# A change to a kernel

A Trainium2 kernel in raw Bass. Each change is traced through the code before it is run; then its result is given, and at the end why.

## The inputs

From the reference program:

~~~python
D_MODEL = 1024
BATCH = 1
SEQ = 256
DEPTH = 1
CHUNK = 64
RET_HEADS = 4
RET_DK = 128
RET_DV = 256
RET_QK_WIDTH = RET_HEADS * RET_DK
RET_V_WIDTH = RET_HEADS * RET_DV
LRU_WIDTH = 1024
LRU_BLOCKS = 4
LRU_BLOCK = LRU_WIDTH // LRU_BLOCKS
LRU_CONV = 4
LRU_C = 8.0
LRU_MIN_RAD = 0.9
LRU_MAX_RAD = 0.999
D_FF = 3 * D_MODEL
FFN_CONV = 3
ROPE_BASE = 10000.0
RMS_EPS = 1e-6
GN_EPS = 1e-6
IN_SIZES = (RET_QK_WIDTH, RET_QK_WIDTH, RET_V_WIDTH, RET_V_WIDTH,
            LRU_WIDTH, LRU_WIDTH, D_MODEL, D_MODEL)
D_IN = sum(IN_SIZES)
SPLIT_POINTS = tuple(sum(IN_SIZES[:i + 1]) for i in range(len(IN_SIZES) - 1))
DEPTH_2 = 2
D_MIX = D_MODEL
GLA_HEADS = 4
GLA_DV = 64
GLA_DK = GLA_DV // 2
GLA_GATE_RANK = 16
GLA_TAU = 16.0
GLA_CHUNK = 64
CONV_CH = D_MIX // 4
CONV_WIDTH = 31
SWA_Q_HEADS = 8
SWA_KV_HEADS = 2
SWA_HEAD_DIM = 64
SWA_WINDOW = 128
SWA_BLOCK = 128
D_FF_2 = 2816
LN_EPS = 1e-5
_drawn_inputs = setup_inputs
def setup_inputs(seed=0):
    out = dict(first_inputs(seed))
    for name, value in second_inputs(seed + 1).items():
        if name != "x":
            out[name + "_2"] = value
    return out
def setup_inputs(seed=0):
    import zlib
    import numpy as np
    out = dict(_drawn_inputs(seed))
    spreads = {}
    factors = {'merge_gate_b': 8.0,
     'ret_gn_w': 4.042,
     'lru_b_r': 52.164,
     'lru_b_i': 29.375,
     'ffn_conv_b': 2.881,
     'conv_ln_b_2': 3.617,
     'lru_conv_b': 3.187,
     'norm2_w': 2.786}
    for name, (base, spread) in spreads.items():
        noise = np.random.default_rng([zlib.crc32(name.encode()), seed]).standard_normal(out[name].shape)
        drawn = base * np.exp(spread * noise) if base else spread * noise
        out[name] = __import__('jax').numpy.asarray(drawn.astype(out[name].dtype))
    for name, factor in factors.items():
        out[name] = (out[name] * factor).astype(out[name].dtype)
    return out
~~~

## The kernel

This version passes the check below. Parts that the changes do not touch are left out, as marked.

~~~python
from contextlib import ExitStack
import numpy as np
import concourse.bass as bass
from concourse import mybir
F32 = mybir.dt.float32
F32R = mybir.dt.float32r
I32 = mybir.dt.int32
U8 = mybir.dt.uint8
ACT = mybir.ActivationFunctionType
ALU = mybir.AluOpType
AX = mybir.AxisListType.X
P = 128
T = 256
TT = T // P
D = 1024
KT = D // P
UC = 256
FT = UC // P
NS = 3
# ... lines 20 to 22 left out
LAYERS = 2
# ... lines 24 to 27 left out
LEV = 8
# ... lines 29 to 42 left out
UL_MIX = NF2 + 12
UL_WOUT = UL_MIX + 9
UL_UP_B = UL_WOUT + 4
UL = UL_UP_B + NF2 + 12
TOTAL_UNITS = U1_END + LAYERS * UL
QUERY_UNITS = [U1_END + UL * l + UL_MIX + 6 + n for l in range(LAYERS) for n in range(2)]
# ... lines 49 to 76 left out
    both, last = units[:-HELD], units[-HELD:]
    return [(c, t) for c in both for t in range(TT)] + [(c, t) for t in range(TT) for c in last]
def head_passes(units):
    first, both = units[:HELD], units[HELD:]
# ... lines 81 to 90 left out
        c += UL_UP_B
        order += head_passes(range(c, c + NF2)) + tail_passes(range(c + NF2, c + NF2 + 12))
    done = {key: n + 1 for n, key in enumerate(order)}
    return done, {c: max(done.get((c, t), 0) for t in range(TT)) for c in range(TOTAL_UNITS)}
DONE, USED = pass_counts()
(N_LRU, N_IN, N_UP1, N_F, N_L) = (-2, -1, 0, 1, 2)
# ... lines 97 to 102 stand in the diff
        return 2 + t
    return 4 + 4 * (i - 1) + t + 2 * (not post)
VCOL = 128
V1 = {"norm1": 0, "gate_b": 8, "gn": 24, "lconv_w": 32, "lconv_b": 64, "b_r": 72, "b_i": 80, "lam": 88,
      "norm2": 96, "norm_f": 104}
V1B = {"fconv_w": 0, "fconv_b": 72}
VL = {"norm": 0, "conv_w": 48, "conv_b": 110, "ln_g": 112, "ln_b": 114, "gla_g": 116}
def tables():
    t = {}
    a = np.arange(P)
    t["ident"] = np.eye(P)
# ... lines 114 to 119 left out
    half = (a[:, None] // 64 * 64 + np.arange(64)[None, :])
# ... lines 121 to 123 left out
        after = (a[:, None] > mid[None, :]) & (a[:, None] <= a[None, :])
        before = (a[:, None] > a[None, :]) & (a[:, None] <= mid[None, :])
# ... lines 126 to 139 left out
    names, at, parts = {}, 0, []
# ... lines 141 to 146 left out
COLS, TABLE, MASKS = tables()
NKEEP = COLS["alibi"][1]
NFIRST = COLS["lev"][0]
def after(eng, s, n, e=0):
# ... lines 151 to 154 left out
def build(nc, io, out):
    with ExitStack() as ctx:
        def sb(name, shape, dt=F32, scope=ctx):
            return scope.enter_context(nc.sbuf_tensor(name, shape, dt))
        def sem(name):
            return ctx.enter_context(nc.semaphore(name))
        x_t = sb("x_t", [P, TT, D])
        hn = sb("hn", [P, KT, T])
        sq = sb("sq", [P, KT, T])
        a_pair = sb("a_pair", [P, 2 * KT * T + 128], F32R)
        bs = ExitStack()
        b_pair = sb("b_pair", [P, 2 * KT * T + 128], F32R, scope=bs)
        bs.close()
        diag = sb("diag", [P, 32, P])
        b_rest = sb("b_rest", [P, 128])
        def operand_pair(space, at):
            both = space[:, at:at + 2 * KT * T].rearrange("p (s k n) -> p s k n", s=2, k=KT)
            return both[:, 0], both[:, 1]
        def a_tiles(stage):
            return operand_pair(a_pair, A_AT[stage])
# ... lines 175 to 180 stand in the diff
        keep = sb("keep", [P, NKEEP])
        def const(name):
            return keep[:, COLS[name][0]:COLS[name][1]]
        ident, means, headsel = const("ident"), const("means"), const("headsel")
        masks = sb("masks", [P, LEV - 1, 64], U8)
        vecs = sb("vecs", [P, 4, VCOL])
        var2, rstd2 = sb("var2", [P, 2]), sb("rstd2", [P, 2])
# ... lines 188 to 191 left out
        rb = sb("rb", [P, T])
# ... lines 193 to 196 left out
        sink_row = sb("sink_row", [1, LAYERS * 16])
        sinks = sb("sinks", [P, LAYERS, 16])
        glr_t = sb("glr_t", [32, T])
        w2aug = sb("w2aug", [17, LAYERS, P])
# ... lines 201 to 203 left out
        cos2, sin2 = sb("cos2", [P, T], scope=m1), sb("sin2", [P, T], scope=m1)
# ... lines 205 to 212 left out
        qk_raw, qk_sw, qk_rot = e_xl[:, :, 0:T], e2, e3
# ... lines 214 to 219 left out
        masks_f32 = e7[:, 0:2, :].rearrange("p k n -> p (k n)")[:, 0:(LEV - 1) * 64]
        pos_i, ang_t, ang = e4[:, 0, :].bitcast(I32), e5, e6
# ... lines 222 to 246 left out
        qe = sq[:, :, :].rearrange("p (t a) (b i) -> p t (a b) i", t=TT, b=2)
# ... lines 248 to 251 left out
        stream = [ctx.enter_context(nc.psum_tensor(f"stream{n}", [P, 512], F32)) for n in range(3)]
        psm = ctx.enter_context(nc.psum_tensor("psm", [P, 4, 512], F32))
        ps7 = ctx.enter_context(nc.psum_tensor("ps7", [P, 512], F32))
        raw_loaded = [sem(f"raw_loaded{s}") for s in range(NS)]
        w_hi_ready, w_split, w_half_split, unit_used = (sem(n) for n in (
            "w_hi_ready", "w_split", "w_half_split", "unit_used"))
# ... lines 258 to 268 stand in the diff
            "gain_loaded", "x_added", "y_squared", "x_squared", "xt_full", "pair_gated", "ht_full"))
        var8_ready, rstd8_ready = sem("var8_ready"), sem("rstd8_ready")
        op_ready, op_hi_ready, op_split = sem("op_ready"), sem("op_hi_ready"), sem("op_split")
# ... lines 272 to 279 stand in the diff
            "ez_ready", "lev_ready", "e_ready", "qe_ready", "ke_ready", "zeroed", "gate_ready"))
        half_done, pv_full, pt_full, pt_free = (sem(n) for n in ("half_done", "pv_full", "pt_full", "pt_free"))
        conv_full, centred, centred_var, conv_rstd = (sem(n) for n in (
            "conv_full", "centred", "centred_var", "conv_rstd"))
        near_done, og_sq, yc_ready, yc_sq, silu_in, silu_th, glu_th, gr_th = (sem(n) for n in (
            "near_done", "og_sq", "yc_ready", "yc_sq", "silu_in", "silu_th", "glu_th", "gr_th"))
        up_ready, diag_loaded, dve_tap, tap_product, pool_tap, pe_taps, gla_full, gla_free, ss_ready, ss_exp, p_ready = (sem(n) for n in (
            "up_ready", "diag_loaded", "dve_tap", "tap_product", "pool_tap", "pe_taps", "gla_full", "gla_free", "ss_ready", "ss_exp", "p_ready"))
        N_SMALL, N_LATE = 3, 3
# ... lines 289 to 304 left out
        def up_bank(g, t):
            return (stream[0], stream[1], stream[2], ps7)[2 * (g % 2) + t]
        def h_bank(g):
            return psm[:, 1 + 2 * (g % 2), :]
        def x_count(i, t, h):
            return 4 * i + 2 * t + h + 1
        def pair2(bank):
            return bank.rearrange("p (a b) -> p a b", a=2)
        block = ctx.enter_context(nc.Block())
        @block.sync
        def _(sp):
            def fill(c, halves):
                s = c % NS
                if c >= NS:
# ... lines 319 to 326 stand in the diff
                if i > N_F:
                    sp.wait_ge(x_ready, x_count(i - 1, 1, 1))
                sp.dma_start(gain[:, :], row.broadcast_to([P, D])).then_inc(gain_loaded, 16)
            def wide_up(first, second):
                return lambda r: [(wide(r)[:, :, 0:UC], first), (wide(r)[:, :, UC:2 * UC], second)]
            def wide_plain(src, n=4):
                return lambda r: [(wide(r)[:, 0:n // 2, :], src[:, 0:n // 2, :]), (wide(r)[:, n // 2:n, :], src[:, n // 2:n, :])]
            def plain(src, n=KT):
                return lambda r: [(r[:, 0:4, :], src[:, 0:4, :]), (r[:, 4:n, :], src[:, 4:n, :])]
            def pair(first, second):
                return lambda r: [(r[:, :, 0:P], first), (r[:, :, P:UC], second)]
# ... lines 338 to 347 stand in the diff
                if m == 0:
                    for n in range(2):
                        for k in range(0, KT, 4):
                            fill(c, wide_plain(w_in[:, k:k + 4, at + 512 * n:at + 512 * n + 512]))
                            c += 1
            for name in ("lru_w_r", "lru_w_i"):
                fill(c, plain(io[name][0].rearrange("b (k p) n -> p (b k) n", p=P)))
                c += 1
            for i in range(8):
                fill(c, plain(w_in[:, :, 5120 + UC * i:5120 + UC * i + UC]))
# ... lines 358 to 378 left out
            def ffn(c, l, f, i):
                g_rows, u_rows = rows(io["ffn_w_gate_2"][l, f]), rows(io["ffn_w_up_2"][l, f])
                for j in range(NF2):
# ... lines 382 to 385 left out
                    if f == 0 and j in (12, 14, 16, 18):
                        n = 4 * (j - 12)
                        sp.wait_ge(unit_used, USED[c - UL + UL_WOUT + 3 if l else U1_UP - 1])
                        sp.dma_start(diag[:, n:n + 8, :], io["conv_diag"][:, l, n:n + 8, :]).then_inc(diag_loaded, 16)
                down(c + NF2, io["ffn_w_down_2"][l, f], NF2)
            for l in range(LAYERS):
# ... lines 392 to 407 left out
                sp.wait_ge(psm_full, PSM_1 + PSM_L * l + PSM_CROSS + 1)
                load_gain(io["norm_g_2"][l, 3:4, :], N_L + 3 * l + 1)
                ffn(c0 + UL_UP_B, l, 1, N_L + 3 * l + 2)
            for t in range(TT):
                for h in range(2):
                    sp.wait_ge(x_ready, x_count(NORMS - 1, t, h))
                    sp.dma_start(out[0, t * P:t * P + P, 512 * h:512 * h + 512], halve(x_t, t, h)).then_inc(out_stored, 16)
            sp.wait_ge(out_stored, 4 * 16)
        @block.gpsimd
        def _(pool):
            done = {"root": 0, "head": 0}
            nc.gpsimd.memset(mhalf[:, :], -0.5).then_inc(pool_init, 1)
            nc.gpsimd.memset(one[:, :], 1.0).then_inc(pool_init, 1)
            nc.gpsimd.memset(ones_row[:, :], 1.0).then_inc(pool_init, 1)
            nc.gpsimd.memset(glr_t[:, :], 1.0).then_inc(pool_init, 1)
            pool.wait_ge(pool_init, 4)
            def inverse_root(to, of, n):
                done["root"] += 1
                pool.wait_ge(var_ready, done["root"])
# ... lines 427 to 433 stand in the diff
                for at in [0, 1] * post + [2, 3] * pre:
                    inverse_root(rs4[:, at:at + 1], var4[:, at:at + 1], 1)
                    if up is not None and at < 2:
                        half_lo(up + 1 + at)
            def power_heads(n):
                done["head"] += 1
                pool.wait_ge(var8_ready, done["head"])
                nc.gpsimd.tensor_tensor(rstd8[:, 0:n], var8[:, 0:n], mhalf[:, 0:1].broadcast_to([P, n]),
                                        ALU.pow).then_inc(rstd8_ready, 1)
            inverse_root(rstd2[:, :], var2[:, :], 2)
            pool.wait_ge(o_sq, 1)
            halves = sq[:, :, :].rearrange("p (h d) n -> p h d n", d=2)
# ... lines 446 to 449 left out
            for l in range(LAYERS):
                tile_roots(True, True)
                g_mix = G1_END + GL * l
                pool.wait_ge(group_evac, g_mix + 2)
                nc.gpsimd.memset(s_gla[:, :, :, 0:64], 0.0).then_inc(zeroed, 1)
                nc.gpsimd.memset(up[:, :, 0:TAPS - 1], 0.0).then_inc(zeroed, 1)
                for t in range(TT):
                    pool.wait_ge(group_evac, g_mix + 3)
# ... lines 458 to 479 left out
        def _(act):
            a_hi, _ = a_tiles(N_IN)
# ... lines 482 to 484 left out
                    act.wait_ge(y_squared, count["y"])
                if count["x"]:
                    act.wait_ge(x_squared, count["x"])
            def link(ins):
                count["chain"] += 1
# ... lines 490 to 496 stand in the diff
                s = c % NS
                act.wait_ge(raw_loaded[s], loads(c))
                if c >= NS:
                    act.wait_ge(unit_used, USED[c - NS])
                n = 16 if c in GATE_UNITS else UC
                nc.scalar.activation(w_hi[s][:, :, 0:n], raw[s][:, :, 0:n], ACT.Copy).then_inc(w_hi_ready, 1)
            def norm_hi():
                for k in range(KT):
                    count["normed"] += 1
                    act.wait_ge(normed, count["normed"])
                    nc.scalar.activation(a_hi[:, k, :], hn[:, k, :], ACT.Copy).then_inc(a_hi_ready, 1)
            def y_square(c, t, n, scale, ready=None):
# ... lines 509 to 525 left out
            def turned_hi(i, t, group, col):
                a_hi, _ = a_tiles(i)
                for q, (bank, ks) in enumerate(xt_parts(t)):
                    act.wait_ge(xt_full, xt_count(i, t, q))
                    for n, k in enumerate(ks):
                        ins = nc.scalar.activation(a_hi[:, k, t * P:t * P + P], bank[:, n * P:n * P + P], ACT.Identity,
                                                   scale=vecs[:, group, col + k:col + k + 1])
                    ins.then_inc(a_hi_ready, 1)
            def operand_hi(dst, src, ready, used=0):
                act.wait_ge(*ready)
                if used:
                    act.wait_ge(unit_used, USED[used - 1])
# ... lines 538 to 564 stand in the diff
            act.wait_ge(ang_ready, 1)
            nc.scalar.activation(sin2[:, :], ang[:, 0, :], ACT.Sin, scale=const("sgn")).then_inc(trig_ready, 1)
            act.wait_ge(ang_ready, 2)
            nc.scalar.activation(cos2[:, :], ang[:, 1, :], ACT.Sin).then_inc(trig_ready, 1)
            for u in range(4, 12):
                hi(u + 2)
                if u == 8:
                    act.wait_ge(lam_arg, 1)
                    nc.scalar.activation(sp_t[:, 1, :], sp_t[:, 0, :], ACT.Exp, scale=-1.0).then_inc(lam_exp, 1)
            act.wait_ge(group_evac, 12)
            act.wait_ge(rot_done, 1)
            for k in range(KT):
                nc.scalar.activation(xc[:, k, :], xl[:, k, 3:3 + T], ACT.Identity,
                                     bias=vecs[:, 0, V1["lconv_b"] + k:V1["lconv_b"] + k + 1],
                                     scale=vecs[:, 0, V1["lconv_w"] + 24 + k:V1["lconv_w"] + 25 + k]).then_inc(lru_conv0, 1)
# ... lines 580 to 583 left out
            nc.scalar.activation(sq[:, :, :], o_ret[:, :, :], ACT.Square).then_inc(o_sq, 1)
            for n in range(4):
# ... lines 586 to 588 left out
                nc.scalar.activation(g_ret[:, 2 * n:2 * n + 2, :], pair2(stream[u % 3][:, :]), ACT.Tanh,
                                     scale=0.5).then_inc(act_gate, 1)
            act.wait_ge(group_evac, 16)
            nc.scalar.activation(gel[:, :, :], y_lru[:, :, :], ACT.Square).then_inc(ge_sq, 1)
            for n in range(8):
# ... lines 594 to 601 left out
                for f in range(2):
                    k = 2 * (n % 4) + f
                    col = 8 * (n // 4) + k
                    nc.scalar.activation(dst[:, k, :], stream[g % 3][:, f * T:f * T + T], ACT.Tanh,
                                         bias=half_b[:, col:col + 1], scale=0.5).then_inc(act_gate, 1)
            act.wait_ge(group_evac, G1_RG + 4)
            nc.scalar.activation(a_lru[:, :, :], la, ACT.Exp).then_inc(lru_act, 1)
            nc.scalar.activation(la, la, ACT.Tanh).then_inc(lru_act, 1)
            for n in range(8):
# ... lines 611 to 616 left out
                for f in range(2):
                    k = 2 * (n % 4) + f
                    col = 16 + 8 * (n // 4) + k
                    nc.scalar.activation(dst[:, k, :], stream[g % 3][:, f * T:f * T + T], ACT.Tanh,
                                         bias=half_b[:, col:col + 1], scale=0.5).then_inc(act_gate, 1)
                if n == 0:
                    act.wait_ge(ge_cube, 1)
                    nc.scalar.activation(gel[:, :, :], gel[:, :, :], ACT.Tanh, scale=SQ2PI * GELU_C).then_inc(ge_th, 1)
                    operand_hi(b_tiles(B_RETO)[0], o_ret[:, :, :], op(2), U1_GATES)
                    act.wait_ge(lru_act, 1)
                    nc.scalar.activation(a_sq[:, :, :], a_lru[:, :, :], ACT.Square).then_inc(lru_act, 1)
# ... lines 628 to 648 left out
            def hidden_hi(j):
                act.wait_ge(group_evac, G1_UP + j + 1)
                nc.scalar.activation(h_hi[:, j, :], hb[:, j % 3, :], ACT.Copy).then_inc(h_hi_ready, 1)
            def gelu_tanh(j):
                act.wait_ge(cube_ready, j + 1)
                nc.scalar.activation(th[:, j % 3, :], cub[:, j % 3, :], ACT.Tanh, scale=SQ2PI * GELU_C).then_inc(th_ready, 1)
            for j in range(NF1):
                act.wait_ge(unit_used, USED[U1_UP + j])
                nc.scalar.activation(cg[:, j % 3, :], stream[(G1_UP + j) % 3][:, 0:T], ACT.Identity,
                                     bias=vecs[:, 1, V1B["fconv_b"] + j:V1B["fconv_b"] + j + 1],
                                     scale=vecs[:, 1, V1B["fconv_w"] + 2 * NF1 + j:V1B["fconv_w"] + 2 * NF1 + j + 1]
# ... lines 660 to 684 left out
            def ffn(c0, f):
# ... lines 686 to 688 left out
                for j in range(NF2):
                    g = j // 2
                    if j % 2:
                        for t in range(TT):
                            act.wait_ge(unit_used, DONE[c0 + j, t])
                            act.wait_ge(rstd_ready, root_count(norm_of(f), False, t))
                            nc.scalar.activation(th_t[:, 2 * (g % 2) + t, :], up_bank(g, t)[:, 0:UC], ACT.Tanh,
                                                 scale=rs4[:, 2 + t:3 + t]).then_inc(th_ready, 1)
# ... lines 697 to 730 left out
            for l in range(LAYERS):
# ... lines 732 to 750 left out
                def tap_products(first, to):
                    act.wait_ge(up_ready, l + 1)
                    for n in range(first, to):
# ... lines 754 to 757 left out
                        nc.scalar.activation(tap_ring[:, SUM_AT[n] % RING_N, :] if tap else tap_sum[f], up[:, f, tap:tap + T],
                                             ACT.Copy, scale=vecs[:, 2 + l, at:at + 1]).then_inc(tap_product, 1)
                act.wait_ge(unit_used, USED[cm])
                act.wait_ge(rstd_ready, root_count(N_L + 3 * l, False, 1))
                for t in range(TT):
                    ins = nc.scalar.activation(vg[:, t, :], stream[gm % 3][:, t * T:t * T + T], ACT.Identity,
                                               scale=rs4[:, 2 + t:3 + t])
                ins.then_inc(group_evac, 1)
# ... lines 766 to 779 left out
                act.wait_ge(group_evac, gm + 5)
                nc.scalar.activation(th2[:, :, :], th2[:, :, :], ACT.Tanh, scale=0.5).then_inc(glu_th, 1)
# ... lines 782 to 786 left out
                nc.scalar.activation(vs[:, :, :], ps7[:, 0:T].rearrange("p (t n) -> p t n", t=TT), ACT.Copy).then_inc(ps7_free, 1)
                act.wait_ge(psm_full, psm0 + PSM_CROSS + 1)
                nc.scalar.activation(s_cross[:, :, :], psm[:, :, 0:P], ACT.Copy).then_inc(psm_free, 1)
# ... lines 790 to 796 left out
                nc.scalar.activation(sq2[:, :, :], pair2(psm[:, 3, :]), ACT.Square).then_inc(og_sq, 1)
                nc.scalar.activation(og[:, :, :], pair2(psm[:, 3, :]), ACT.Copy).then_inc(gla_free, 1)
                turned_probabilities(0, [psm[:, m, :] for m in range(3)])
                act.wait_ge(group_evac, gm + 9)
                nc.scalar.activation(th2[:, :, :], gr[:, :, :], ACT.Tanh, scale=0.5).then_inc(gr_th, 1)
# ... lines 802 to 831 left out
        def _(dve):
            V = nc.vector
            chain = {"n": 0, "e": 0}
            count = {"a_lo": 0, "op_lo": 0}
            def mark(ins):
                chain["n"] += 1
                ins.then_inc(dve_chain, 1)
                return chain["n"]
            def link(ins):
                after(dve, dve_chain, mark(ins), chain["e"])
            def lo(c):
# ... lines 843 to 849 stand in the diff
                                ALU.subtract).then_inc(w_split, 1)
            def operand_lo(dst, src, hi_part):
                count["op_lo"] += 1
                dve.wait_ge(op_hi_ready, count["op_lo"])
                V.tensor_tensor(dst, src, hi_part.bitcast(F32), ALU.subtract).then_inc(op_split, 1)
            def inv_rms(p7):
                dve.wait_ge(ps7_full, p7 + 1)
                V.tensor_copy(rb[:, :], ps7[:, T:2 * T]).then_inc(ps7_free, 1)
                dve.wait_ge(ps7_free, p7 + 1)
            def normalise(group, col):
                def lo_tile(k):
                    dve.wait_ge(a_hi_ready, k + 1)
                    V.tensor_tensor(a_lo[:, k, :], hn[:, k, :], a_hi[:, k, :].bitcast(F32),
                                    ALU.subtract).then_inc(a_split, 1)
                for k in range(KT):
                    V.scalar_tensor_tensor(out=hn[:, k, :], in0=psm[:, k // 2, k % 2 * T:k % 2 * T + T],
                                           scalar=vecs[:, group, col + k:col + k + 1],
                                           in1=rb[:, :], op0=ALU.mult, op1=ALU.mult).then_inc(normed, 1)
# ... lines 868 to 871 left out
            def turned_lo(i, t, group, col):
                a_hi, a_lo = a_tiles(i)
                for q, (bank, ks) in enumerate(xt_parts(t)):
                    dve.wait_ge(a_hi_ready, KT + xt_count(i, t, q))
                    for n, k in enumerate(ks):
                        tok = slice(t * P, t * P + P)
                        V.scalar_tensor_tensor(out=a_lo[:, k, tok], in0=bank[:, n * P:n * P + P],
                                               scalar=vecs[:, group, col + k:col + k + 1],
                                               in1=a_hi[:, k, tok].bitcast(F32), op0=ALU.mult,
                                               op1=ALU.subtract).then_inc(a_split, 1)
# ... lines 882 to 888 left out
            def add_half(c, t, n):
                dve.wait_ge(unit_used, DONE[c, t])
                V.tensor_tensor(halve(x_t, t, n), halve(x_t, t, n), y_bank(t, n), ALU.add).then_inc(x_added, 1)
# ... lines 892 to 894 left out
            def residual(i, t, gained_at):
                dve.wait_ge(rstd_ready, root_count(i, True, t))
                for h in range(2):
                    dve.wait_ge(dve_chain, gained_at[h])
                    V.scalar_tensor_tensor(out=halve(x_t, t, h), in0=halve(y_gain, t, h), scalar=rs4[:, t:t + 1],
                                           in1=halve(x_t, t, h), op0=ALU.mult, op1=ALU.add).then_inc(x_ready, 1)
# ... lines 901 to 909 left out
            def angles(n):
                two_pi = 2 * np.pi
                c1 = 6.28125
                c2 = round((two_pi - c1) * 2 ** 20) / 2 ** 20
                c3 = two_pi - c1 - c2
                shift, offset = ((0.0, 0.0), (0.25, np.pi / 2))[n]
                if n == 0:
                    link(V.tensor_copy(ang_t[:, 0, :], pos_i))
                    link(V.tensor_scalar(ang_t[:, 1, :], ang_t[:, 0, :], const("invf"), None, ALU.mult))
                r = ang[:, n, :]
                link(V.tensor_scalar(ang_t[:, 2, :], ang_t[:, 1, :], 1 / two_pi, shift, ALU.mult, ALU.add))
                link(V.tensor_scalar(ang_t[:, 2, :], ang_t[:, 2, :], MAGIC, -MAGIC, ALU.add, ALU.add))
                link(V.scalar_tensor_tensor(out=r, in0=ang_t[:, 2, :], scalar=-c1, in1=ang_t[:, 1, :],
                                            op0=ALU.mult, op1=ALU.add))
                for cn in (c2, c3):
# ... lines 925 to 949 stand in the diff
            for n in range(4):
                u = 4 + n
                if n == 0:
                    mark(V.tensor_tensor(qk_raw, qk_raw, over_tiles(cos2[:, :]), ALU.mult))
                elif n == 1:
                    rot1 = mark(V.tensor_tensor(qk_sw[:, :, :], qk_sw[:, :, :], over_tiles(sin2[:, :]), ALU.mult))
# ... lines 956 to 961 stand in the diff
                    m = slice(n - 1, n + 1)
                    for t in range(TT):
                        ins = V.tensor_reduce(v_sum[:, t, m], pair2(y_bank(t, n // 2)), AX, ALU.add)
                    link(ins)
                    for t in range(TT):
                        total = v_sum[:, t, m].rearrange("p (h o) -> p h o", o=1).broadcast_to([P, 2, DV])
                        ins = V.scalar_tensor_tensor(out=pair2(v_ret[:, t, 512 * (n // 2):512 * (n // 2) + 512]), in0=total,
                                                     scalar=-1.0 / DV, in1=pair2(y_bank(t, n // 2)),
                                                     op0=ALU.mult, op1=ALU.add)
                    ins.then_inc(group_evac, 2)
                if n == 3:
                    dve.wait_ge(late_loaded, 16 * N_LATE)
                    V.tensor_copy(masks[:, :, :].rearrange("p n i -> p (n i)"), masks_f32)
# ... lines 975 to 980 left out
                    V.tensor_tensor(sp_t[:, 0, :], lam, sp_t[:, 3, :], ALU.max).then_inc(lam_arg, 1)
                    V.tensor_scalar(sp_t[:, 2, :], lam, 0.0, 4.0, ALU.min, ALU.mult)
            dve.wait_ge(rot_done, 1)
            link(V.memset(xl[:, :, 0:3], 0.0))
            for n in range(4):
# ... lines 986 to 988 left out
                V.tensor_copy(xl[:, 2 * n:2 * n + 2, 3:3 + T], pair2(stream[u % 3][:, :])).then_inc(group_evac, 1)
                if n == 0:
                    dve.wait_ge(lam_exp, 1)
# ... lines 992 to 1000 left out
            for n in range(4):
# ... lines 1002 to 1004 left out
                V.tensor_copy(y_lru[:, 2 * n:2 * n + 2, :], pair2(stream[u % 3][:, :])).then_inc(group_evac, 1)
# ... lines 1006 to 1010 left out
                if n < 3:
                    tap = 2 - n
                    for k in range(KT):
                        if n == 0:
                            dve.wait_ge(lru_conv0, k + 1)
                        else:
                            dve.wait_ge(dve_chain, at[k])
# ... lines 1018 to 1030 left out
            for n in range(4):
                u = 16 + n
                lo(u + 2)
                dve.wait_ge(act_gate, n + 1)
                V.scalar_tensor_tensor(out=g_ret[:, 2 * n:2 * n + 2, :], in0=g_ret[:, 2 * n:2 * n + 2, :], scalar=1.0,
                                       in1=pair2(stream[u % 3][:, :]), op0=ALU.add, op1=ALU.mult).then_inc(group_evac, 1)
# ... lines 1037 to 1044 left out
            for n in range(8):
                if n % 4 == 3:
                    lo(U1_RG + n // 4 + 2)
                dve.wait_ge(act_gate, 4 + 2 * n + 2)
# ... lines 1049 to 1055 left out
                ins.then_inc(group_evac, 1)
# ... lines 1057 to 1059 left out
            dve.wait_ge(group_evac, 20)
# ... lines 1061 to 1065 left out
            for n in range(8):
                lo(U1_GATES + n + 2)
                dve.wait_ge(act_gate, 20 + 2 * n + 2)
                dst = (ga if n < 4 else gb)[:, 2 * (n % 4):2 * (n % 4) + 2, :]
                V.tensor_scalar(dst, dst, 0.5, 0.5, ALU.mult, ALU.add).then_inc(group_evac, 1)
                if n == 1:
                    operand_lo(b_tiles(B_RETO)[1], o_ret[:, :, :], b_tiles(B_RETO)[0])
                if n == 2:
                    dve.wait_ge(lru_act, 3)
# ... lines 1075 to 1440 left out
        def _(pe):
            passed = {"n": 0}
            a_hi, a_lo = a_tiles(N_IN)
            def mm(dst, lhs, rhs, start, stop):
                return nc.tensor.matmul(dst, lhs, rhs, start=start, stop=stop, skip_group_check=True)
            def split_unit(c):
                pe.wait_ge(w_split, c + 1)
            def end_pass(ins, c, t=0):
                passed["n"] += 1
                assert DONE[c, t] == passed["n"], (c, t)
                ins.then_inc(unit_used, 1)
            def feature_major(s, dst, tiles, hi_t, lo_t, first, last, kts=range(KT), ready=None):
                for n, (lhs, at) in enumerate(tiles):
                    for k in kts:
                        if ready and n == 0:
                            ready(k)
                        to = dst[:, at:at + T]
# ... lines 1458 to 1465 left out
            def token_major(s, dst, col, width, at, begin, a_hi, a_lo, tiles=range(TT), ready=None):
                for t in tiles:
                    to = dst[:, at + t * width:at + t * width + width]
# ... lines 1469 to 1509 left out
            def spin(bank, n):
                for _ in range(n):
                    mm(bank[:, 0:P], ident, ident, True, True)
            def turn(i, t, src):
                for bank, ks in xt_parts(t):
                    pe.wait_ge(x_ready, x_count(i, t, ks[0] // 4))
                    for n, k in enumerate(ks):
                        ins = nc.tensor.transpose(bank[:, n * P:n * P + P], src[:, t, k * P:k * P + P], ident)
                    ins.then_inc(xt_full, 1)
            def bank_free(g):
                if g > 2:
                    pe.wait_ge(group_evac, g - 2)
            def a_ready(i, t):
                return lambda k: pe.wait_ge(a_split, KT + 2 * KT * i + KT * t + k + 1)
            def inverse_rms(rstd):
# ... lines 1525 to 1546 stand in the diff
                feature_major(c % NS, bank, BOTH[0:1], hi_t, lo_t, True, False, ready=ready)
                if between:
# ... lines 1549 to 1557 stand in the diff
                if u == 4:
                    pe.wait_ge(ps7_free, PS7_SINK)
# ... lines 1560 to 1565 stand in the diff
                    ins = mm(ps7[:, 4 * t + h:4 * t + h + 1], sq[:, 2 * h, t * P:t * P + P], means[:, 1:2],
                             t + h == 0, t == 1 and h == 3)
                return ins
            for u in range(8, 20):
                if u == 17:
                    pe.wait_ge(ps7_free, PS7_1)
                    project(u, u, stream[u % 3], a_hi, a_lo, between=lambda: head_variance(0))
                    head_variance(1).then_inc(stat_full, 1)
                else:
                    project(u, u, stream[u % 3], a_hi, a_lo)
                if u == 9:
                    pe.wait_ge(rot_done, 1)
# ... lines 1578 to 1655 left out
            def ffn(c0, f, i, next_turn):
                a_hi, a_lo = a_tiles(i - 1)
# ... lines 1658 to 1674 left out
            for l in range(LAYERS):
# ... lines 1676 to 1680 left out
                a_hi, a_lo = a_tiles(i)
# ... lines 1682 to 1706 left out
                def window_scores(b):
# ... lines 1708 to 1710 left out
                    for n in range(4):
                        half, j = n % 2, 2 * b + n // 2
# ... lines 1713 to 1832 left out
                def window_out():
                    for h in range(SWH):
                        f, part = h // 2, slice(SWD * (h % 2), SWD * (h % 2) + SWD)
                        half, j = h // 4, h % 4
# ... lines 1837 to 1839 left out
                        to = stream[f // 2]
# ... lines 1841 to 1887 left out
def kernel(**inputs):
# ... lines 1889 to 1892 left out
    vec_rows = np.zeros((P, 4, VCOL), np.float32)
# ... lines 1894 to 1906 left out
    gate2 = np.concatenate([np.asarray(inputs["gla_w_gate2_2"]), np.asarray(inputs["gla_b_gate_2"])[:, None]], axis=1)
# ... lines 1908 to 1921 left out
    io = {name: nc.dram_tensor(f"in_{name}", a.shape, mybir.dt.from_np(a.dtype), kind="ExternalInput").ap()
# ... lines 1923 to 1927 left out
~~~

## The check

Each version is built for the chip and then run in the instruction-level simulator with its race detector on. The run must end, and the outputs must be finite and agree with the reference within bounds. A version can fail by a data race, a semaphore race, a deadlock, NaN or inf, wrong values, a read of memory that it has not written, or a refusal by the build. The simulator fills memory that was never written with NaN and refuses most reads of bytes that still belong to an earlier tile.

## Change 1, to the kernel above

~~~diff
--- before.py
+++ after.py
@@ -97,6 +97,8 @@
 NORMS = N_L + 3 * LAYERS
 B_RG, B_RETO, B_OUT, B_MIX = range(4)
 A_AT = {N_IN: 4, N_LRU: 16, N_UP1: 16, N_F: 0, N_L: 16, N_L + 1: 0, N_L + 2: 0, N_L + 3: 16, N_L + 4: 0}
+E_AT = 48
+EARLY = 2
 B_AT = {B_RG: 16, B_RETO: 16, B_OUT: 0, B_MIX: 0}
 def root_count(i, post, t):
     if i == N_UP1:
@@ -175,6 +177,7 @@
         def b_tiles(stage):
             return operand_pair(b_pair, B_AT[stage])
         a_hi, a_lo = a_tiles(N_IN)
+        e_hi, e_lo = operand_pair(b_pair, E_AT)
         raw = [sb(f"raw{s}", [P, KT, UC]) for s in range(NS)]
         w_hi = [sb(f"w_hi{s}", [P, KT, UC], F32R) for s in range(NS)]
         w_lo = [sb(f"w_lo{s}", [P, KT, UC], F32R) for s in range(NS)]
@@ -258,11 +261,14 @@
         rg_done, group_evac = sem("rg_done"), sem("group_evac")
         psm_full, psm_free, ps7_full, ps7_free, stat_full = (sem(n) for n in (
             "psm_full", "psm_free", "ps7_full", "ps7_free", "stat_full"))
-        x_loaded, ident_loaded, vecs_loaded, small_loaded, late_loaded = (sem(n) for n in (
-            "x_loaded", "ident_loaded", "vecs_loaded", "small_loaded", "late_loaded"))
-        x_turned, x_stat, vecs_turned, out_stored = (sem(n) for n in (
-            "x_turned", "x_stat", "vecs_turned", "out_stored"))
-        pool_init, dve_chain, act_chain = sem("pool_init"), sem("dve_chain"), sem("act_chain")
+        x_loaded, early_loaded = [sem(f"x_loaded{h}") for h in range(2)], [sem(f"early_loaded{n}") for n in range(2 * EARLY)]
+        early_w_hi, early_w_split, early_hi_ready, early_split = (sem(n) for n in (
+            "early_w_hi", "early_w_split", "early_hi_ready", "early_split"))
+        ident_loaded, first_loaded, vecs_loaded, small_loaded, late_loaded = (sem(n) for n in (
+            "ident_loaded", "first_loaded", "vecs_loaded", "small_loaded", "late_loaded"))
+        x_turned, x_stat, vecs_turned, vecs_ready, out_stored = (sem(n) for n in (
+            "x_turned", "x_stat", "vecs_turned", "vecs_ready", "out_stored"))
+        pool_init, dve_chain, act_chain, pool_chain = (sem(n) for n in ("pool_init", "dve_chain", "act_chain", "pool_chain"))
         x_ready, var_ready, rstd_ready, normed, a_hi_ready, a_split = (sem(n) for n in (
             "x_ready", "var_ready", "rstd_ready", "normed", "a_hi_ready", "a_split"))
         gain_loaded, x_added, y_squared, x_squared, xt_full, pair_gated, ht_full = (sem(n) for n in (
@@ -272,8 +278,8 @@
         hb_ready = sem("hb_ready")
         th_ready, h_hi_ready, h_split, tap_ready, conv_done, csq_ready, cube_ready = (sem(n) for n in (
             "th_ready", "h_hi_ready", "h_split", "tap_ready", "conv_done", "csq_ready", "cube_ready"))
-        ang_ready, trig_ready, swapped, rot_done, act_gate, lam_arg, lam_exp, lru_conv0, lru_act = (sem(n) for n in (
-            "ang_ready", "trig_ready", "swapped", "rot_done", "act_gate", "lam_arg", "lam_exp", "lru_conv0", "lru_act"))
+        ang_ready, trig_ready, rot_done, act_gate, lam_arg, lam_exp, lru_conv0, lru_act = (sem(n) for n in (
+            "ang_ready", "trig_ready", "rot_done", "act_gate", "lam_arg", "lam_exp", "lru_conv0", "lru_act"))
         o_pair, o_sq, ge_sq, ge_cube, ge_th, ge_done, v_ready, sqrt_done = (sem(n) for n in (
             "o_pair", "o_sq", "ge_sq", "ge_cube", "ge_th", "ge_done", "v_ready", "sqrt_done"))
         ez_ready, lev_ready, e_ready, qe_ready, ke_ready, zeroed, gate_ready = (sem(n) for n in (
@@ -319,8 +325,8 @@
                     sp.wait_ge(w_split, c - NS + 1)
                     if c - NS in POOL_UNITS:
                         sp.wait_ge(w_half_split, POOL_UNITS.index(c - NS) + 1)
-                elif c:
-                    sp.wait_ge(raw_loaded[c - 1], 32)
+                elif c == EARLY:
+                    sp.wait_ge(early_loaded[1], 16)
                 for dst, src in halves(raw[s]):
                     sp.dma_start(dst, src).then_inc(raw_loaded[s], 16)
             def load_gain(row, i):
@@ -338,10 +344,18 @@
             def interleaved(first, second):
                 return lambda r: [(r[:, :, SWD * (2 * j + g):SWD * (2 * j + g) + SWD], src[:, :, SWD * j:SWD * j + SWD])
                                   for j in range(2) for g, src in enumerate((first, second))]
-            sp.dma_start(x_t[:, :, :], io["x"][0].rearrange("(t p) d -> p t d", p=P)).then_inc(x_loaded, 16)
             w_in = rows(io["w_in"][0])
-            c = 0
-            for at, m in ((0, 2), (512, 2), (1024, 0), (3072, 4), (4096, 4), (2048, 4)):
+            x_rows = io["x"][0].rearrange("(t p) d -> p t d", p=P)
+            def early(c, h):
+                sp.dma_start(raw[c][:, 4 * h:4 * h + 4, :],
+                             w_in[:, 4 * h:4 * h + 4, UC * c:UC * c + UC]).then_inc(early_loaded[2 * c + h], 16)
+            for h in range(2):
+                sp.dma_start(x_t[:, :, 512 * h:512 * h + 512], x_rows[:, :, 512 * h:512 * h + 512]).then_inc(x_loaded[h], 16)
+                early(0, h)
+            early(1, 0)
+            early(1, 1)
+            c = EARLY
+            for at, m in ((512, 2), (1024, 0), (3072, 4), (4096, 4), (2048, 4)):
                 for i in range(m):
                     fill(c, plain(w_in[:, :, at + UC * i:at + UC * i + UC]))
                     c += 1
@@ -427,7 +441,7 @@
                 nc.gpsimd.tensor_tensor(to, of, mhalf[:, 0:1].broadcast_to([P, n]), ALU.pow).then_inc(rstd_ready, 1)
             def half_lo(c):
                 s = c % NS
-                pool.wait_ge(w_hi_ready, c + 1)
+                pool.wait_ge(w_hi_ready, c + 1 - EARLY)
                 nc.gpsimd.tensor_tensor(w_lo[s][:, 4:KT, :], raw[s][:, 4:KT, :], w_hi[s][:, 4:KT, :].bitcast(F32),
                                         ALU.subtract).then_inc(w_half_split, 1)
             def tile_roots(post, pre, up=None):
@@ -490,7 +504,7 @@
                 ins.then_inc(act_chain, 1)
                 act.wait_ge(act_chain, count["chain"])
             def loads(c):
-                return 32 * (c // NS + 1 + sum(q <= c and q % NS == c % NS for q in QUERY_UNITS))
+                return 32 * (c // NS + (c % NS >= EARLY) + sum(q <= c and q % NS == c % NS for q in QUERY_UNITS))
             def hi(c):
                 if c >= TOTAL_UNITS:
                     return
@@ -538,27 +552,49 @@
                 nc.scalar.activation(dst, src, ACT.Copy).then_inc(op_hi_ready, 1)
             def op(n):
                 return op_ready, n
+            def early_hi(k):
+                act.wait_ge(vecs_ready, 1)
+                act.wait_ge(x_turned, k // 2 + 1)
+                nc.scalar.activation(e_hi[:, k, :], psm[:, k // 2, k % 2 * T:k % 2 * T + T], ACT.Identity,
+                                     scale=vecs[:, 0, V1["norm1"] + k:V1["norm1"] + k + 1]).then_inc(early_hi_ready, 1)
+            def early_w(c, h):
+                act.wait_ge(early_loaded[2 * c + h], 16)
+                nc.scalar.activation(w_hi[c][:, 4 * h:4 * h + 4, :], raw[c][:, 4 * h:4 * h + 4, :], ACT.Copy).then_inc(early_w_hi, 1)
+            staged = sq[:, 0:2, :].rearrange("p a b -> p (a b)")
             act.dma_start(keep[:, 0:NFIRST], io["table"][:, 0:NFIRST]).then_inc(ident_loaded, 16)
-            act.dma_start(sq[:, 0:2, :].rearrange("p a b -> p (a b)"), io["vec_rows"]).then_inc(vecs_loaded, 16)
-            act.wait_ge(x_loaded, 16)
+            act.dma_start(staged[:, 0:VCOL], io["vec_rows"][:, 0:VCOL]).then_inc(first_loaded, 16)
+            for k in range(2):
+                early_hi(k)
+            early_w(0, 0)
+            for k in range(2, 6):
+                early_hi(k)
+            early_w(0, 1)
+            for k in range(6, KT):
+                early_hi(k)
+            act.dma_start(pos_i, io["positions"].broadcast_to([P, T])).then_inc(small_loaded, 16)
+            act.dma_start(sink_row[:, :], io["sink_row"]).then_inc(small_loaded, 16)
+            act.dma_start(w2aug[:, :, :].rearrange("p l n -> p (l n)"), io["gate2"]).then_inc(small_loaded, 16)
+            act.dma_start(staged[:, VCOL:4 * VCOL], io["vec_rows"][:, VCOL:4 * VCOL]).then_inc(vecs_loaded, 16)
+            early_w(1, 0)
+            early_w(1, 1)
+            for h in range(2):
+                act.wait_ge(x_loaded[h], 16)
             for t in range(TT):
                 nc.scalar.activation(x_scrap[:, t, :], x_t[:, t, :], ACT.Square,
                                      accum_out=ms2[:, t:t + 1]).then_inc(x_stat, 1)
-            hi(0)
-            act.dma_start(pos_i, io["positions"].broadcast_to([P, T])).then_inc(small_loaded, 16)
-            act.dma_start(sink_row[:, :], io["sink_row"]).then_inc(small_loaded, 16)
-            act.dma_start(w2aug[:, :, :].rearrange("p l n -> p (l n)"), io["gate2"]).then_inc(small_loaded, 16)
-            act.dma_start(masks_f32, io["masks"]).then_inc(late_loaded, 16)
-            act.dma_start(keep[:, NFIRST:NKEEP], io["table"][:, NFIRST:NKEEP]).then_inc(late_loaded, 16)
-            norm_hi()
-            hi(1)
             for u in range(4):
-                hi(u + 2)
+                if u != 1:
+                    hi(u + 2)
                 act.wait_ge(unit_used, USED[u])
                 for half in range(2):
                     to, of = 64 * half, 64 * (1 - half)
-                    nc.scalar.activation(qk_sw[to:to + 64, 2 * u:2 * u + 2, :], pair2(stream[u % 3][of:of + 64, :]),
-                                         ACT.Copy).then_inc(swapped, 1)
+                    nc.scalar.activation(qk_sw[to:to + 64, 2 * u:2 * u + 2, :], pair2(stream[u % 3][of:of + 64, :]), ACT.Copy)
+                nc.scalar.activation(qk_raw[:, 2 * u:2 * u + 2, :], pair2(stream[u % 3][:, :]), ACT.Copy).then_inc(group_evac, 1)
+                if u == 0:
+                    hi(3)
+                    norm_hi()
+            act.dma_start(masks_f32, io["masks"]).then_inc(late_loaded, 16)
+            act.dma_start(keep[:, NFIRST:NKEEP], io["table"][:, NFIRST:NKEEP]).then_inc(late_loaded, 16)
             act.wait_ge(a_split, KT)
             act.dma_start(hn[:, 0:6, :].rearrange("p k n -> p (k n)"),
                           io["table"][:, COLS["ret"][0]:COLS["ret"][1]]).then_inc(late_loaded, 16)
@@ -843,7 +879,7 @@
                 if c >= TOTAL_UNITS:
                     return
                 s = c % NS
-                dve.wait_ge(w_hi_ready, c + 1)
+                dve.wait_ge(w_hi_ready, c + 1 - EARLY)
                 n = 16 if c in GATE_UNITS else UC
                 ks = slice(0, 4 if c in POOL_UNITS else KT)
                 V.tensor_tensor(w_lo[s][:, ks, 0:n], raw[s][:, ks, 0:n], w_hi[s][:, ks, 0:n].bitcast(F32),
@@ -925,25 +961,43 @@
                     link(V.scalar_tensor_tensor(out=r, in0=ang_t[:, 2, :], scalar=-cn, in1=r, op0=ALU.mult, op1=ALU.add))
                 link(V.tensor_scalar(r, r, offset, 3.1415925, ALU.add, ALU.min))
                 V.tensor_scalar(r, r, -3.1415925, None, ALU.max).then_inc(ang_ready, 1)
+            def early_lo(k):
+                dve.wait_ge(early_hi_ready, k + 1)
+                V.scalar_tensor_tensor(out=e_lo[:, k, :], in0=psm[:, k // 2, k % 2 * T:k % 2 * T + T],
+                                       scalar=vecs[:, 0, V1["norm1"] + k:V1["norm1"] + k + 1],
+                                       in1=e_hi[:, k, :].bitcast(F32), op0=ALU.mult, op1=ALU.subtract).then_inc(early_split, 1)
+            def early_w(c, h):
+                dve.wait_ge(early_w_hi, 2 * c + h + 1)
+                half = slice(4 * h, 4 * h + 4)
+                V.tensor_tensor(w_lo[c][:, half, :], raw[c][:, half, :], w_hi[c][:, half, :].bitcast(F32),
+                                ALU.subtract).then_inc(w_split if h else early_w_split, 1)
+            dve.wait_ge(vecs_turned, 1)
+            V.tensor_copy(vecs[:, 0, :], stream[2][:, 0:VCOL]).then_inc(vecs_ready, 1)
+            dve.wait_ge(vecs_ready, 1)
+            for k in range(2):
+                early_lo(k)
+            early_w(0, 0)
+            for k in range(2, 6):
+                early_lo(k)
+            early_w(0, 1)
+            for k in range(6, KT):
+                early_lo(k)
+            early_w(1, 0)
+            early_w(1, 1)
             dve.wait_ge(x_stat, TT)
             V.tensor_scalar(var2[:, :], ms2[:, :], 1 / D, RMS_EPS, ALU.mult, ALU.add).then_inc(var_ready, 1)
-            dve.wait_ge(x_turned, 4)
+            lo(2)
+            lo(3)
             inv_rms(PS7_N0)
-            dve.wait_ge(vecs_turned, 1)
-            ins = V.tensor_copy(vecs[:, :, :], stream[2][:, :].rearrange("p (g c) -> p g c", g=4))
-            lo(0)
-            link(ins)
             normalise(0, V1["norm1"])
-            lo(1)
-            for u in range(4):
-                lo(u + 2)
-                dve.wait_ge(swapped, 2 * u + 2)
-                V.tensor_copy(qk_raw[:, 2 * u:2 * u + 2, :], pair2(stream[u % 3][:, :])).then_inc(group_evac, 1)
-                if u == 0:
-                    dve.wait_ge(small_loaded, 16 * N_SMALL)
-                if u < 2:
-                    angles(u)
+            lo(4)
+            lo(5)
+            dve.wait_ge(small_loaded, 16 * N_SMALL)
+            angles(0)
+            angles(1)
             dve.wait_ge(trig_ready, 2)
+            V.tensor_tensor(cos2[:, :], cos2[:, :], rb[:, :], ALU.mult)
+            link(V.tensor_tensor(sin2[:, :], sin2[:, :], rb[:, :], ALU.mult))
             dve.wait_ge(group_evac, 4)
             def over_tiles(ap):
                 return ap.rearrange("p (o n) -> p o n", o=1).broadcast_to([P, KT, T])
@@ -956,6 +1010,9 @@
                 elif n == 2:
                     dve.wait_ge(dve_chain, rot1)
                     V.tensor_tensor(qk_rot[:, :, :], qk_raw, qk_sw[:, :, :], ALU.add).then_inc(rot_done, 1)
+                if n == 0:
+                    dve.wait_ge(vecs_turned, 2)
+                    V.tensor_copy(vecs[:, 1:4, :], psm[:, 1, 0:3 * VCOL].rearrange("p (g c) -> p g c", g=3)).then_inc(vecs_ready, 1)
                 lo(u + 2)
                 if n % 2:
                     dve.wait_ge(unit_used, USED[u])
@@ -1525,22 +1582,38 @@
                 for t in range(TT):
                     ins = mm(ps7[:, T + t * P:T + t * P + P], rstd[:, t:t + 1].broadcast_to([P, P]), ident, t == 0, t == 1)
                 ins.then_inc(ps7_full, 1)
+            staged = sq[:, 0:2, :].rearrange("p a (b c) -> p (a b) c", b=2)
             pe.wait_ge(ident_loaded, 16)
-            pe.wait_ge(x_loaded, 16)
-            for k in range(KT):
-                for t in range(TT):
-                    at = (k % 2) * T + t * P
-                    ins = nc.tensor.transpose(psm[:, k // 2, at:at + P], x_t[:, t, k * P:k * P + P], ident)
-                if k % 2:
-                    ins.then_inc(x_turned, 1)
-            pe.wait_ge(rstd_ready, 1)
-            inverse_rms(rstd2)
-            pe.wait_ge(vecs_loaded, 16)
-            staged = sq[:, 0:2, :].rearrange("p a (b c) -> p (a b) c", b=2)
-            for n in range(4):
-                ins = nc.tensor.transpose(stream[2][:, n * P:n * P + P], staged[:, n, :], ident)
-            ins.then_inc(vecs_turned, 1)
-            spin(stream[1], 14)
+            pe.wait_ge(first_loaded, 16)
+            nc.tensor.transpose(stream[2][:, 0:P], staged[:, 0, :], ident).then_inc(vecs_turned, 1)
+            for h in range(2):
+                pe.wait_ge(x_loaded[h], 16)
+                for k in range(4 * h, 4 * h + 4):
+                    for t in range(TT):
+                        at = (k % 2) * T + t * P
+                        ins = nc.tensor.transpose(psm[:, k // 2, at:at + P], x_t[:, t, k * P:k * P + P], ident)
+                    if k % 2:
+                        ins.then_inc(x_turned, 1)
+                spin(stream[1], 4)
+            def early_unit(c, middle=None):
+                to, h, l = stream[c], w_hi[c], w_lo[c]
+                for k in range(KT):
+                    if k == 0:
+                        pe.wait_ge(early_w_split, c + 1)
+                    if k == KT // 2:
+                        if middle:
+                            middle()
+                        split_unit(c)
+                    pe.wait_ge(early_split, k + 1)
+                    for f in range(2):
+                        at, n = slice(f * T, f * T + T), slice(f * P, f * P + P)
+                        mm(to[:, at], h[:, k, n], e_hi[:, k, :], k + f == 0, False)
+                        mm(to[:, at], h[:, k, n], e_lo[:, k, :], False, False)
+                        ins = mm(to[:, at], l[:, k, n], e_hi[:, k, :], False, k == KT - 1 and f == 1)
+                end_pass(ins, c)
+            def norm_roots():
+                pe.wait_ge(rstd_ready, 1)
+                inverse_rms(rstd2)
             def project(c, g, bank, hi_t, lo_t, ready=None, between=None):
                 split_unit(c)
                 bank_free(g)
@@ -1549,9 +1622,15 @@
                     between()
                 end_pass(feature_major(c % NS, bank, BOTH[1:2], hi_t, lo_t, False, True), c)
             for u in range(8):
-                if u < 4:
-                    project(u, u, stream[u % 3], a_hi, a_lo, (lambda k: pe.wait_ge(a_split, k + 1)) if u == 0 else None)
+                if u < EARLY:
+                    early_unit(u, norm_roots if u else None)
+                elif u < 4:
+                    project(u, u, stream[u % 3], e_hi, e_lo)
                 else:
+                    if u == 4:
+                        pe.wait_ge(a_split, KT)
+                    if u == 6:
+                        pe.wait_ge(vecs_ready, 2)
                     n, m = divmod(u - 4, 2)
                     for t in range(TT):
                         wide_pass(u, t, y_bank(t, n), a_hi, a_lo, range(4 * m, 4 * m + 4), m == 0, m == 1)
@@ -1560,6 +1639,10 @@
                     pe.wait_ge(pool_init, 2)
                     pe.wait_ge(small_loaded, 16 * N_SMALL)
                     mm(ps7[:, 0:LAYERS * 16], ones_row[:, :], sink_row[:, :], True, True).then_inc(ps7_full, 1)
+                    pe.wait_ge(vecs_loaded, 16)
+                    for n in range(3):
+                        ins = nc.tensor.transpose(psm[:, 1, n * P:n * P + P], staged[:, n + 1, :], ident)
+                    ins.then_inc(vecs_turned, 1)
             def head_variance(t):
                 pe.wait_ge(o_pair, 1)
                 for h in range(HEADS):
~~~

### Trace

1. The hunks in order.
 - Constants: `E_AT = 48`, `EARLY = 2`; `e_hi, e_lo` become a view of `b_pair`.
 - Semaphores: `x_loaded` is split in two. `early_*`, `first_loaded`, `vecs_ready` and `pool_chain` are added, and `swapped` goes.
 - Sync queue: x and units 0 and 1 load in halves, and `fill` starts at c = 2.
 - Pool and `lo`: `w_hi_ready` thresholds drop by `EARLY`. `loads` changes.
 - ACT: `early_hi`, `early_w`, moved DMAs, and `qk_raw` written here.
 - DVE: `early_lo`, `early_w`, `vecs` copied in two parts, `cos2`/`sin2` multiplied by `rb`.
 - PE: `vec_rows` group 0 transposed first, `early_unit`, the other groups at u == 4 into psm bank 1.

2. Does the early pair fit? `b_pair` has 2*8*256+128 = 4224 columns, and 48+4096 = 4144 lies within it. Its bytes are reused by `diag` (4096) and `b_rest` (128). The printed `diag` load belongs to the second network, long after unit 3. The B_RETO write is gated by `U1_GATES`, also after unit 3. Growth in SBUF is nil.

3. Slot counts. Units 0 and 1 signal `early_loaded`, so `raw_loaded[0]` first rises at unit 3.
 - `loads(2)` = 32*(0+1) = 32; `loads(3)` = 32*(1+0) = 32; `loads(4)` = 32; `loads(5)` = 32*(1+1) = 64. Each matches two 16-increments per fill.
 - `w_hi_ready`: hi(2) gives 1 and lo(2) waits 2+1-2 = 1; lo(3) waits 2.
 - `w_split`: early_w(0,1) gives 1, early_w(1,1) gives 2, lo(2) gives 3, so `split_unit(c)` still means c+1. Fill(3) waits for 1, which follows both reads of `raw[0]`.
 - Per-half semaphores keep two DMAs from sharing one count. The counts agree.

4. Is there a cycle?
 - ACT runs early_hi 0,1, early_w(0,0), early_hi 2..5, early_w(0,1), early_hi 6,7, early_w(1,0), early_w(1,1). DVE follows the same order.
 - PE unit 0 needs `early_w_split` 1, `early_split` up to 8 and `w_split` 1, none of which needs a unit to have ended.
 - DVE then does var2, lo(2) and lo(3). lo(3) needs hi(3), after ACT sees USED[0], which unit 0 gives.
 - PE unit 1 calls `norm_roots` at k = 4, which needs only var2 and Pool. DVE `inv_rms` follows and normalise runs against ACT `norm_hi`, placed after hi(3).
 - ACT then goes to u = 1, u = 2 with hi(4) needing USED[1], and u = 3 with hi(5) needing USED[2]. PE unit 3 needs `group_evac` 1, already given by ACT at u = 0.
 - DVE lo(4), lo(5) and the angles follow; ACT sines come after its loop. PE u == 4 needs a_split 8 and w_split 5. No cycle closes.

5. `vecs` in parts. PE transposes group 0 into stream[2] columns 0:128 after `ident_loaded` and `first_loaded`; DVE copies it and gives `vecs_ready` 1, which ACT `early_hi` waits for. Norm1 is column 0..7 of group 0, and the lambda, gate and lru-conv columns below 128 are in it too. Groups 1..3 are staged by the second DMA into other columns and waited through `vecs_loaded`. The printed readers of groups 1 to 3 come after DVE has copied them. Unit 2's write to stream[2] follows `w_split` 3, which is behind the DVE copy in DVE order.

6. Does the u == 4 transpose harm psm bank 1? Its old contents, x transposed for k = 2,3, are last read by DVE normalise. PE has waited a_split 8; the last `a_lo` follows every normalise read, and ACT's reads ended earlier. `y_bank` is in left-out lines. The new `vecs_ready` 2 wait at u == 6 fits bank 1 belonging to n = 1, and nothing printed contradicts that.

7. PSUM accumulation in `early_unit`: start is True only for k+f == 0. The PSUM page of the Trainium skill says such a matmul clears the bits of the whole 2 KiB bank, so f = 1's first matmul finds clear bits and overwrites, then adds. Stream[1]'s spin leftovers are cleared the same way. Sound.

8. Values. q and k are now projected from x times norm1, without the root. Per-token `rb` enters through `cos2*rb` and `sin2*rb`, and rotation is linear per token, so the result equals the former. `link` orders both products before use. `rb` still holds norm 0, and `hn` still feeds units 4 onward.

9. ACT now writes `qk_sw` halves, then `qk_raw` with `group_evac`. Only the last carries the increment, and the PSUM page states ACT is strict FIFO. DVE waits `group_evac` 4 before reading either, and only then adds its own increments, so no wait can be met by the wrong increment.

10. Moved DMA of `pos_i` (e4) now precedes the `x_scrap` squares. Could they share bytes? The definition of `x_scrap` is left out. Before the change the DMA was issued behind those squares with no wait on them, which would have been unordered if they overlapped; so the printed lines point to separate bytes. In the printed lines `staged` in `sq` is not written until the later `o_ret` square.

11. Riskiest overlap: `early_lo(0)` reads psm bank 0 once `early_hi_ready` is 1, while ACT may go on to `early_hi(1)`, also bank 0. Is that ordered? Nothing orders the two. Both are reads, of columns 0:256 and 256:512, so no value depends on order. The Trainium skill's PSUM page says two engines reading one bank and quadrant at once do collide on silicon. Whether the simulator's detector counts read against read is not shown by the printed lines. PE's writes to the bank are complete, by `x_turned` per bank.

12. Weighing: counts, order, values and memory close. One doubt is left, the read-read sharing of a psm bank in step 11. If the detector counts it, the failure is a bank conflict on nearly every schedule. Since no bytes are written there, a pass is the likelier forecast. The riskiest new write, the transposes into bank 1, is closed by `pe.wait_ge(a_split, KT)`.

Verdict before the run: it passes the check (chance of passing: 66 in 100).

### Result

The version failed with a data race.

~~~text
PsumBankConflict: PSUM bank conflict (core 0): DVE READ(psm) and the earlier Activation READ(psm) both use PSUM bank 3, partitions 0-31, and nothing orders them: the earlier instruction is Activation instruction #4 and engine DVE is only synchronized with Activation instructions through #3.
Prior Instruction I-1116 : ACT Activation wait:S[x_turned]>=1 out=[dt.float32r@b_pair_set+304:[[4224, 128], [1, 256]]] in=[dt.float32@psm_set+256:[[2048, 128], [1, 256]], 0, dt.float32@vecs_set+1:[[512, 128], [1, 1]], 0] func=ActivationFunctionType.Identity  update:S[early_hi_ready]++1
Current Instruction I-3118 : DVE TensorScalarPtr wait:S[early_hi_ready]>=1 out=[dt.float32r@b_pair_set+2096:[[4224, 128], [1, 256]]] in=[dt.float32@psm_set:[[2048, 128], [1, 256]], dt.float32@vecs_set:[[512, 128], [1, 1]], dt.float32@b_pair_set+48:[[4224, 128], [1, 256]]] op0=AluOpType.mult reverse0=False op1=AluOpType.subtract reverse1=False apply_transpose=False is_tensor_scalar_addr=False is_scalar_tensor_tensor=True is_tensor_tensor_scan=False negate_second_output=False  update:S[early_split]++1
~~~

## Trying a fix

Step 11 found it: Activation #4, I-1116, is `early_hi(1)` (psm+256); I-3118 is `early_lo(0)` (psm+0), synchronized only through #3. Both use bank 3, `psm` bank 0. Each bank serves two k, so the wait must count both ACT reads: 2, 4, 6, 8.

~~~diff
--- before.py
+++ after.py
@@ -963,5 +963,5 @@
                 V.tensor_scalar(r, r, -3.1415925, None, ALU.max).then_inc(ang_ready, 1)
             def early_lo(k):
-                dve.wait_ge(early_hi_ready, k + 1)
+                dve.wait_ge(early_hi_ready, k // 2 * 2 + 2)
                 V.scalar_tensor_tensor(out=e_lo[:, k, :], in0=psm[:, k // 2, k % 2 * T:k % 2 * T + T],
                                        scalar=vecs[:, 0, V1["norm1"] + k:V1["norm1"] + k + 1],
~~~

Both ACT reads of a bank now precede either DVE read, for all four pairs. ACT never waits on DVE within its early sequence and gives 2, then 6, then 8 increments around `early_w`, so the raised waits are reachable and close no cycle. The increments still total 8. The remaining risk is a second fault hidden so far, in left-out definitions such as `x_scrap` or `y_bank`; the printed orderings make success the likelier outcome. Chance of passing: 84 in 100.

The patched version passed the check.

The pass confirms that waiting for both ACT reads of a bank cures the fault; the patched version was not run on a chip. It gives up only the overlap of an even k's `early_lo` with the next `early_hi` in the same bank. The forecast's "ACT never waits on DVE within its early sequence" is false: `early_hi` waits for `vecs_ready` 1, which DVE gives before its first `early_lo`, so no cycle closes.

## Why change 1 failed

The rule is in the Trainium skill's PSUM page: a ScalarE read that overlaps in time with a VectorE read in one bank and quadrant raises `PSUM_COLLISION` on trn2, disjoint columns included, and the readers mostly get wrong data. Before the change `norm_hi` read `hn` in SBUF, so only DVE's `normalise` read these `psm` tiles. A run on the chip would be harmed if the two reads overlap in time, which is likely here.

The trace in hindsight. Step 11 found the exact pair and then excused it: "Both are reads, of columns 0:256 and 256:512, so no value depends on order." That contradicts the page it cited, where colliding readers mostly get wrong data. Step 12 repeated the error with "Since no bytes are written there, a pass is the likelier forecast." The wait `k + 1` beside the index `k // 2`, with that page's rule on reads, was enough to decide it.

Step 4 tested only for a cycle and did not ask which ACT reads remain when DVE is released.

Step 10 rests on the left-out definition of `x_scrap`. Its inference of separate bytes fits the pass of the patched version.

To carry over. When ACT and DVE both access one PSUM bank in the same quadrant, check that the handshake covers every access there, not only those of the one tile: even two reads of disjoint columns conflict when nothing orders them.
